# A change to a kernel

A Trainium2 kernel in raw Bass. Each change is traced through the code before it is run; then its result is given, and at the end why.

## The inputs

From the reference program:

~~~python
D_MODEL = 1024
BATCH = 1
SEQ = 256
DEPTH = 1
POOL_WINDOWS = (2, 4, 8, 16)
N_POOL_GROUPS = len(POOL_WINDOWS)
POOL_GROUP_DIM = D_MODEL // 8
POOL_WIDTH = N_POOL_GROUPS * POOL_GROUP_DIM
SSD_WIDTH = D_MODEL
SSD_HEAD_DIM = 64
SSD_HEADS = SSD_WIDTH // SSD_HEAD_DIM
SSD_GROUPS = 2
HEADS_PER_GROUP = SSD_HEADS // SSD_GROUPS
SSD_STATE = 128
SSD_CONV = 4
SSD_CHUNK = 128
CONV_DIM = SSD_WIDTH + 2 * SSD_GROUPS * SSD_STATE
MIX_WIDTH = POOL_WIDTH + SSD_WIDTH
IN_PROJ_DIM = POOL_WIDTH + SSD_WIDTH + CONV_DIM + SSD_HEADS
PEER_HEADS = 8
PEER_TOPK = 16
N_KEYS = 128
N_EXPERTS = N_KEYS * N_KEYS
D_KEY = 256
PEER_BLOCK = 128
N_MOD = 6
EPS = 1e-6
CHUNK = 64
LRU_WIDTH = D_MODEL
LRU_HEADS = 8
LRU_HEAD_DIM = LRU_WIDTH // LRU_HEADS
LRU_CONV = 4
LRU_C = 8.0
CONV_WIDTH = D_MODEL
CONV_GROUPS = 8
CONV_K = 3
N_BRANCHES = 2
IN_COLS = 2 * LRU_WIDTH + 3 * CONV_WIDTH + N_BRANCHES * D_MODEL
PEER_NKEYS = 128
PEER_N = PEER_NKEYS * PEER_NKEYS
PEER_DKEY = 256
def setup_inputs(seed=0):
    out = dict(first_inputs(seed))
    for name, value in second_inputs(seed + 1).items():
        if name != "x":
            out[name + "_2"] = value
    return out
def setup_inputs(seed=0):
    import zlib
    import numpy as np
    out = dict(_drawn_inputs(seed))
    spreads = {}
    factors = {'norm_mix': 2.856,
     'norm_ffn': 3.074,
     'pool_b': 3.633,
     'conv_b': 3.037,
     'ssd_norm': 3.465,
     'conv_a_b_2': 2.71,
     'b_a_2': 41.267,
     'b_x_2': 28.609,
     'final_g_2': 23.828,
     'd_skip': 19.202}
    for name, (base, spread) in spreads.items():
        noise = np.random.default_rng([zlib.crc32(name.encode()), seed]).standard_normal(out[name].shape)
        drawn = base * np.exp(spread * noise) if base else spread * noise
        out[name] = __import__('jax').numpy.asarray(drawn.astype(out[name].dtype))
    for name, factor in factors.items():
        out[name] = (out[name] * factor).astype(out[name].dtype)
    return out
~~~

## The kernel

This version passes the check below. Parts that the changes do not touch are left out, as marked.

~~~python
import numpy as np
import concourse.bass as bass
from concourse import mybir
from contextlib import ExitStack
P = 128
D = 1024
KC = D // P
T = 256
TT = T // P
POOL_W = (2, 4, 8, 16)
NPOOL = len(POOL_W)
UPAD = max(POOL_W)
SSD_TILES = 8
XBC_TILES = 12
HEADS = 16
HPG = 8
HD = 64
CH = 128
# ... lines 19 to 21 left out
PH = 8
LISTS = 2 * PH
# ... lines 24 to 26 left out
RING = 3
# ... lines 28 to 33 left out
COL = {}
# ... lines 35 to 41 left out
def decoder_kernel(nc, A, out):
# ... lines 43 to 50 left out
    with ctx:
# ... lines 52 to 54 left out
        def S(name):
            if name not in sems:
                sems[name] = ctx.enter_context(nc.semaphore(name))
            return sems[name]
# ... lines 59 to 61 left out
        HC = KC // 2
# ... lines 63 to 66 left out
        xT = sb("xT", [P, KC, T])
# ... lines 68 to 84 left out
        PS = [ctx.enter_context(nc.psum_tensor(f"ps{i}", [P, 512], fp32)) for i in range(8)]
# ... lines 86 to 89 left out
        def col(name, i, n=1):
            a = COL[name][0] + i
            return prm[:, a:a + n]
# ... lines 93 to 153 left out
        rg = region(8224, KC, T)
        ig = region(10272, KC, T)
# ... lines 156 to 164 left out
        def add(label, src, width=BLK, split=None):
            blocks.append((label, src, width, split))
# ... lines 167 to 173 stand in the diff
                mark("w_dt")
                add("w_in", A["w_dt"], KC * HEADS)
            add("w_in", A["w_in"][j], split="pool")
        def w_in_block(i):
            return first["w_in"] + i + (i >= XBC_TILES)
# ... lines 179 to 186 left out
        def peer_blocks(l):
# ... lines 188 to 190 left out
            mark(f"keys{l}")
            for j in range(2):
# ... lines 193 to 199 stand in the diff
        for s in range(SECT * KC):
            if s == 3 * KC:
# ... lines 202 to 207 left out
        for m in range(KC):
            add("w_out2", A["w_out2"][m], split="dve")
        peer_blocks(1)
# ... lines 211 to 217 stand in the diff
            return at[0] * at[1] if at else 0
        def more_in(at):
# ... lines 220 to 224 left out
        for _, _, _, who in blocks:
# ... lines 226 to 237 left out
        def wait_parts(eng, n, at=None):
            eng.wait_ge(S(f"low_{blocks[n][3]}"), more(at) + (low_no[n] + 1))
# ... lines 240 to 246 left out
        def make_high(act, m, at=None):
            act.wait_ge(S(f"block_in{slot(m)}"), more_in(at) + 16 * (m // RING + 1))
            if at:
                act.wait_ge(S("block_used"), more(at) + (m - RING + 1))
            elif last_split(m) is not None:
                act.wait_ge(S("block_used"), last_split(m) + 1)
            nc.scalar.activation(ring_hi[:, part_slot(m), :], ring[:, slot(m), :],
                                 ACT.Copy).then_inc(S("high"), 1)
        def make_low(eng, ns, n, at=None):
            eng.wait_ge(S("high"), more(at) + (split_no[n] + 1))
            ns.tensor_tensor(ring_lo[:, part_slot(n), :], ring[:, slot(n), :],
                             ring_hi[:, part_slot(n), :].bitcast(fp32), ALU.subtract)\
                .then_inc(S(f"low_{blocks[n][3]}"), 1)
# ... lines 260 to 263 left out
        def _(sp):
            ADA_Q = 4
            def ada_load(s, k):
                buf = (ada_buf if s < 4 else ada_buf_late)[s % 2]
                w = KC * D // ADA_Q
                sp.dma_start(buf.rearrange("p c n -> p (c n)")[:, k * w:(k + 1) * w],
                             A["w_ada"][s][:, k * w:(k + 1) * w]).then_inc(S(f"ada_in{s % 2}_{k}"), 16)
            sp.dma_start(prm[:, :], A["prm"]).then_inc(S("prm_in"), 16)
            sp.dma_start(cst[:, :], A["cst"]).then_inc(S("cst_in"), 16)
            sp.dma_start(xT[:, :, :], A["xT"]).then_inc(S("x_in"), 16)
# ... lines 274 to 276 left out
            def load(n, src, width):
                wait_slot(sp, n)
                sp.dma_start(ring[:, slot(n), 0:width], src).then_inc(S(f"block_in{slot(n)}"), 16)
            def experts(l):
                def table_load(name, i2, m, at=None):
                    if at:
                        sp.wait_ge(S(f"low_{blocks[m - RING][3]}"), more(at) + (low_no[m - RING] + 1))
                        src = A[f"{name}{l}"][ds(i2, 1), :, :].rearrange("a p n -> (a p) n")
                    else:
                        wait_slot(sp, m)
                        src = A[f"{name}{l}"][i2]
                    sp.dma_start(ring[:, slot(m), :], src).then_inc(S(f"block_in{slot(m)}"), 16)
                def down_loads(p, at=None):
                    for k in range(2):
                        table_load("down", more(at) + (2 * p + k), down_ahead(l, p) + k, at)
                for p in range(4):
                    down_loads(p)
# ... lines 294 to 299 stand in the diff
                    src = A[f"z{l}"][ds(more_pairs(at) + p, 1), :, :].rearrange("a p n -> (a p) n") if at \
                        else A[f"z{l}"][p]
                    sp.dma_start(z_back[p % 3], src).then_inc(S(f"z_in{l}_{p % 3}"), 16)
                def up_loads(p, at=None):
                    for k in range(2):
                        table_load("up", more(at) + (2 * p + k), up_ahead(l, p) + k, at)
# ... lines 306 to 312 stand in the diff
                    up_loads(p)
                    z_load(p + 1)
                with sp.Fori(0, 5) as q:
                    for p in range(3, 9):
                        up_loads(p, (q, 12))
                        if p == 8:
# ... lines 319 to 338 stand in the diff
            n = 0
            while n < len(blocks):
                label, src, width, _ = blocks[n]
# ... lines 342 to 345 left out
                else:
                    load(n, src, width)
                    i = n - first["w_in"] - RING
                    if i == 0:
                        sp.dma_start(inv[:, :, :], A["inv"]).then_inc(S("inv_in"), 16)
                    if 0 <= i < 16 and i % 2 == 0:
                        if i % 8 == 0:
                            sp.wait_ge(S("ada_acc"), i // 8 + 1)
                        ada_load(2 + i // 8, i // 2 % 4)
                    if label == "w_out" and (n - first["w_out"]) % 2 == 1:
                        i = (n - first["w_out"]) // 2
                        if i == 0:
                            sp.wait_ge(S("y_gated"), 1)
                            sp.wait_ge(S("pool_out"), 1)
# ... lines 360 to 362 left out
            sp.dma_start(out, hT[:, :, :]).then_inc(S("out_done"), 16)
            sp.wait_ge(S("out_done"), 16)
        @block.tensor
        def _(pe):
            mm = nc.tensor.matmul
# ... lines 368 to 373 left out
            def ada(s):
                pe.wait_ge(S("ada_acc"), s + 1)
                for j in range(KC):
                    last = mm(PS[7][:, s * KC + j:s * KC + j + 1], ada_acc[:, s % 2, j * P:(j + 1) * P],
                              ones[:, 0:1], start=True, stop=True)
                last.then_inc(S("ada_ps"), 1)
# ... lines 380 to 386 left out
            def split_linear(n, psum, at=None, tag=None):
                wait_parts(pe, n, at)
                for c in range(KC):
                    if tag and c % HC == 0:
                        split_ready(pe, tag, c // HC + 1)
                    last = product(psum, parts(n, c * P, (c + 1) * P), (h_hi[:, c, :], h_lo[:, c, :]),
                                   c == 0, c == KC - 1)
                last.then_inc(S("block_used"), 1)
            def linear(n, psum, src, width=P, chunks=KC):
# ... lines 396 to 399 left out
                last.then_inc(S("block_used"), 1)
# ... lines 401 to 404 left out
            def in_product(i):
                if i >= 3:
                    pe.wait_ge(S("w_in_evac"), i - 2 + (i - 3 >= XBC_TILES))
                split_linear(w_in_block(i), PS[i % 3][:, 0:T], tag="mix" if i == 0 else None)
            for i in range(XBC_TILES):
                in_product(i)
                if i == 10:
                    pe.wait_ge(S("mod_ready"), 2)
                    ada(2)
# ... lines 414 to 421 stand in the diff
                last = nc.tensor.transpose(PS[7][:, P + i * HEADS:P + (i + 1) * HEADS],
# ... lines 423 to 428 left out
            for b in range(4):
                for k in range(4):
                    last = nc.tensor.transpose(PS[3 + b][:, k * P:(k + 1) * P],
# ... lines 432 to 437 stand in the diff
                    k = g * NCH + c
# ... lines 439 to 451 stand in the diff
                    pe.wait_ge(S("ecs_ready"), h - len(ROW_BANKS) + 1)
                mm(PS[ROW_BANKS[h % 4]][:, 0:T], ident[0:HEADS, h:h + 1].to_broadcast([HEADS, P]),
                   dts[0:HEADS, 4, :], start=True, stop=True).then_inc(S("rows_ps"), 1)
            pe.wait_ge(S("xdt_ready"), 4)
            pe.wait_ge(S("btok_ready"), 1)
# ... lines 457 to 508 left out
            def peer(l):
# ... lines 510 to 517 left out
                for half in range(2):
# ... lines 519 to 527 left out
                    last.then_inc(S("block_used"), 1)
                def down_block(m, p, k, at=None):
                    split_linear(m + k, PS[4 + p % 2][:, k * T:(k + 1) * T], at)
                def down_ahead_pair(p, at=None, gate_turn=None):
                    if p >= 2:
                        pe.wait_ge(S(f"act_done{l}"), more_pairs(at) + (p - 1))
                    for k in range(2):
                        if gate_turn is not None:
                            gates(gate_turn + k)
                        down_block(down_ahead(l, p), p, k, at)
                def gates(it):
                    for half in range(2):
                        pe.wait_ge(S(f"onehot{l}"), 2 * it + (half + 1))
                        if not (isinstance(it, int) and it == 0):
                            pe.wait_ge(S(f"g_evac{l}"), 2 * it + (half - 1))
                        for k in range(4):
# ... lines 544 to 565 stand in the diff
                        wait_parts(pe, m + k, at)
                        for tt in range(TT):
                            a = k * T + tt * P
                            for f in range(2):
                                last = product(PS[tt * 2 + f][:, :],
                                               (w_hi[:, p % 2, a:a + P], w_lo[:, p % 2, a:a + P]),
                                               parts(m + k, f * 512, (f + 1) * 512),
                                               start and k == 0, stop and k == 1)
                        last.then_inc(S("block_used"), 1)
                def down(m, p, at=None):
                    pe.wait_ge(S(f"wf_ready{l}"), more_pairs(at) + (p - 1))
                    for k in range(2):
                        down_block(m, p, k, at)
                pe.wait_ge(S(f"pickT_ready{l}"), TT)
                pe.wait_ge(S(f"g_evac{l}"), T // 4)
                for p in range(3):
                    up(up_ahead(l, p), p, start=p == 0)
# ... lines 583 to 609 stand in the diff
                        last.then_inc(S(f"yT_ps{l}"), 1)
            peer(0)
# ... lines 612 to 634 stand in the diff
                    pe.wait_ge(S("w_out2_evac"), m - 3)
                split_linear(first["w_out2"] + m, PS[m % 4][:, 0:T], tag="merged" if m == 0 else None)
            peer(1)
            norm_sum("fin")
# ... lines 639 to 645 stand in the diff
                        .then_inc(S("sq_ready"), 1)
                act.wait_ge(S("sumsq"), NORMS.index(tag) + 1)
                A_(rstd, PS[bank][:, 0:T], ACT.Sqrt, bias=epsc[:, 0:1], scale=1.0 / D).then_inc(S("rms"), 1)
            def split_h(tag, src):
                for f in range(2):
                    normed(act, tag, f + 1)
# ... lines 652 to 659 stand in the diff
                    evac(j)
            act.wait_ge(S("prm_in"), 16)
            A_(cact[:, :], col("c", 0, 8), ACT.Silu).then_inc(S("cact_ready"), 1)
# ... lines 663 to 668 stand in the diff
                src = PS[i % 3][:, 0:T]
                if i < 12:
                    A_(xbc_in[:, i, TAPS - 1:], src, ACT.Copy).then_inc(S("w_in_evac"), 1)
                elif i < 16:
                    A_(u_pad[:, i - 12, UPAD:], src, ACT.Copy).then_inc(S("w_in_evac"), 1)
                else:
                    A_(zs[:, i - 16, :], src, ACT.Silu).then_inc(S("w_in_evac"), 1)
                if i == 11:
                    act.wait_ge(S("block_used"), first["w_dt"] + 1)
                    A_(dts[0:HEADS, 0, :], PS[5][0:HEADS, 0:T], ACT.Identity,
                       bias=prm[0:HEADS, COL["dt_bias"][0]:COL["dt_bias"][0] + 1]).then_inc(S("w_in_evac"), 1)
                    act.wait_ge(S("w_in_evac"), 13)
                    A_(dts[0:HEADS, 1, :], dts[0:HEADS, 0, :], ACT.Abs).then_inc(S("dt_abs"), 1)
                    act.wait_ge(S("dt_abs"), 1)
                    A_(dts[0:HEADS, 1, :], dts[0:HEADS, 1, :], ACT.Exp, scale=-1.0).then_inc(S("dt_exp"), 1)
                    A_(lru_s[0:HEADS, 0, 0:1], prm[0:HEADS, COL["a_log"][0]:COL["a_log"][0] + 1], ACT.Exp)\
                        .then_inc(S("alog_exp"), 1)
                if i == 14:
                    act.wait_ge(S("dt_1pe"), 1)
                    A_(dts[0:HEADS, 3, :], dts[0:HEADS, 2, :], ACT.Ln).then_inc(S("dt_ln"), 1)
                if i == 16:
                    act.wait_ge(S("conv_ready"), 1)
                    A_(xbc[:, :, :], xbc[:, :, :], ACT.Silu).then_inc(S("xbc_ready"), 1)
                if i == 17:
                    act.wait_ge(S("acs_ready"), 1)
                    A_(dts[0:HEADS, 5, 0:CH], dts[0:HEADS, 4, 0:CH], ACT.Exp, scale=-1.0,
                       bias=dts[0:HEADS, 4, CH - 1:CH]).then_inc(S("dte_ready"), 1)
                if i == 20:
                    act.wait_ge(S("btok_ps"), 1)
# ... lines 698 to 710 stand in the diff
            act.wait_ge(S("st_ps"), 1)
            A_(stT[:, 0:512], PS[4][:, :], ACT.Copy)
            A_(stT[:, 512:1024], PS[5][:, :], ACT.Copy).then_inc(S("st_ready"), 1)
            act.wait_ge(S("tok_ready"), 1)
            for h in range(HEADS):
# ... lines 716 to 719 left out
                A_(ecs[:, h % 2, :], PS[ROW_BANKS[h % 4]][:, CH:2 * CH], ACT.Exp).then_inc(S("ecs_ready"), 1)
                for c in range(NCH):
                    last = A_(dec[:, h % 2, c * CH:(c + 1) * CH], seg[:, h % 2, c * CH:(c + 1) * CH], ACT.Exp,
                              bias=tok[:, 2 + c, h:h + 1])
                last.then_inc(S("dec_ready"), 1)
# ... lines 725 to 736 stand in the diff
                        for q in range(2):
                            i = half * 8 + q * 4
                            last = A_(sc[:, tt, i:i + 4, :],
# ... lines 740 to 745 stand in the diff
                        if gate_turn is not None:
                            gates(gate_turn + k)
                        make_high(act, m + RING + k, at)
                    act.wait_ge(S("block_used"), more(at) + (m + 2))
                    if p >= 2:
                        act.wait_ge(S(f"z_out{l}_{p % 2}"), 8 * more_pairs(at) + 16 * (p // 2))
                    A_(wf[:, p % 2, :], PS[4 + p % 2][:, :], gelu).then_inc(S(f"act_done{l}"), 1)
                    act.wait_ge(S(f"act_done{l}"), more_pairs(at) + (p + 1))
                    dst = A[f"z{l}"][ds(more_pairs(at) + p, 1), :, :].rearrange("a p n -> (a p) n") if at \
                        else A[f"z{l}"][p]
                    act.dma_start(dst, wf[:, p % 2, :]).then_inc(S(f"z_out{l}_{p % 2}"), 16)
                def gates(it):
                    for half in range(2):
                        act.wait_ge(S(f"g_ps{l}"), 2 * it + (half + 1))
                        t0 = it * 8 + half * 4
# ... lines 761 to 768 stand in the diff
                    for p in range(6, 12):
                        ahead_pair(p, (q, 12))
# ... lines 771 to 781 stand in the diff
                        act.wait_ge(S("block_used"), more(at) + used)
                    A_(w_hi[:, p % 2, :], wf[:, p % 2, :], ACT.Copy).then_inc(S(f"w_high{l}"), 1)
                def up_pair(p, at=None, following=True):
                    m = up_ahead(l, p)
                    if following:
# ... lines 787 to 802 stand in the diff
                    make_high(act, m + 4, at)
                    apply_gelu(m, p + 1, at)
# ... lines 805 to 808 left out
                    for k in (6, 7, 8):
                        make_high(act, m + k, at)
                    apply_gelu(m + 4, p + 2, at)
# ... lines 812 to 835 stand in the diff
            act.wait_ge(S("lam_abs"), 1)
            A_(lru_s[:, 1, :], lru_s[:, 1, :], ACT.Exp, scale=-1.0).then_inc(S("lam_exp"), 1)
            act.wait_ge(S("lam_1pe"), 1)
# ... lines 839 to 847 stand in the diff
                    for k in range(KC):
                        if k % 4 == 3:
# ... lines 850 to 864 stand in the diff
                if s == 4 * KC:
                    act.wait_ge(S("lam_ready"), 1)
                    act.wait_ge(S("gate_evac"), KC)
# ... lines 868 to 873 left out
                if s == 5 * KC:
                    act.wait_ge(S("mult_sq"), 1)
                    A_(th[:, :, :], th[:, :, :], ACT.Sqrt).then_inc(S("mult_ready"), 1)
                A_(dst, src, fn).then_inc(S("in2_evac"), 1)
# ... lines 878 to 884 stand in the diff
            counts = {}
            def link(ins, signal="dve_chain", by=1):
                counts[signal] = counts.get(signal, 0) + by
                ins.then_inc(S(signal), by)
                dve.wait_ge(S(signal), counts[signal])
            TTn, TS, STT = v.tensor_tensor, v.tensor_scalar, v.scalar_tensor_tensor
            def norm_dve(tag, src, dst, scale, shift=None):
                dve.wait_ge(S("rms"), NORMS.index(tag) + 1)
                link(v.reciprocal(rstd, rstd))
                for f in range(2):
                    half = range(f * HC, (f + 1) * HC)
# ... lines 896 to 902 left out
            def split_low(tag, src):
                for f in range(2):
                    half = slice(f * HC, (f + 1) * HC)
# ... lines 906 to 908 left out
            def ada(s):
                for k in range(4):
                    ada_piece(s, k)
# ... lines 912 to 990 left out
            link(v.tensor_copy(tok[:, 4, :], tok_ps[:, 4 * HEADS:5 * HEADS]), "tok_ready")
# ... lines 992 to 1038 left out
            for m in range(KC):
# ... lines 1040 to 1042 left out
                dve.wait_ge(S("block_used"), first["w_out"] + 2 * m + 2)
# ... lines 1044 to 1046 left out
            def top16(src, src2, vals, idx, rows, finish):
# ... lines 1048 to 1057 left out
                link(last)
                for r in rows:
# ... lines 1060 to 1070 stand in the diff
                    top16(lambda r: sc[:, tt, r, :], lambda r: sc2[:, tt, r, :], lambda r: vv[:, tt, r, :],
                          lambda r: ii[:, tt, r, :], range(LISTS), "dve_chain")
# ... lines 1073 to 1131 left out
                def low(m, at=None):
                    make_low(dve, v, m, at)
# ... lines 1134 to 1138 left out
                def weigh_back(p, at=None):
                    in_loop = 32 * at[0] if at else 0
                    dve.wait_ge(S(f"z_in{l}_{p % 3}"), in_loop + 16 * (p // 3 + 1))
                    weigh(p, z_back[p % 3], at)
                def weigh_bank(p, at=None):
                    dve.wait_ge(S(f"act_done{l}"), more_pairs(at) + (p + 1))
                    weigh(p, PS[4 + p % 2][:, :], at)
                def weights_low(p, at=None):
                    dve.wait_ge(S(f"w_high{l}"), more_pairs(at) + (p + 1))
# ... lines 1148 to 1159 stand in the diff
                        weigh_back(p + 1, at)
                        weights_low(p + 1, at)
                    low(m + RING, at)
                    low(m + RING + 1, at)
                for p in range(3):
                    up_pair(p)
# ... lines 1166 to 1172 stand in the diff
                    low(m + 4, at)
                    weigh_bank(p + 1, at)
# ... lines 1175 to 1178 left out
                    for k in (6, 7, 8):
                        low(m + k, at)
                    weigh_bank(p + 2, at)
# ... lines 1182 to 1202 stand in the diff
                            src = PS[4 + tt * 2 + q][:, k * P:(k + 1) * P]
                            if l == 0:
# ... lines 1205 to 1211 stand in the diff
            split_low("mix2", hT[:, :, :])
            v.memset(xa[:, :, 0:TAPS - 1], 0.0)
# ... lines 1214 to 1235 left out
            dve.wait_ge(S("in2_evac"), KC)
# ... lines 1237 to 1249 left out
            dve.wait_ge(S("in2_evac"), 5 * KC)
            link(TTn(cbv[:, :, TAPS_B - 1:], cbv[:, :, TAPS_B - 1:], vb[:, :, :], ALU.mult))
            link(conv(rg, cbv, "conv_b_w", None, TAPS_B))
# ... lines 1253 to 1266 stand in the diff
                dve.wait_ge(S("block_used"), first["w_out2"] + m + 1)
                TTn(xT[:, m, :], PS[m % 4][:, 0:T], xT[:, m, :], ALU.add).then_inc(S("w_out2_evac"), 1)
# ... lines 1269 to 1272 left out
        def _(pool):
# ... lines 1274 to 1278 left out
            g_ = nc.gpsimd
            n = 0
            def link(ins):
                nonlocal n
                n += 1
                ins.then_inc(S("pool_chain"), 1)
                pool.wait_ge(S("pool_chain"), n)
            for g, w in enumerate(POOL_W):
                cur, half = u_pad[:, g, :], 0
                step = 1
                while step < w:
                    dst = p_sum[:, half, :]
                    link(g_.tensor_tensor(dst[:, UPAD:], cur[:, UPAD:], cur[:, UPAD - step:UPAD - step + T], ALU.add))
                    cur, half, step = dst, 1 - half, step * 2
# ... lines 1293 to 1298 left out
            def peer(l):
                normed(pool, f"ffn{l}")
                pool.dma_start(A["x_spill"], xT[:, :, :]).then_inc(S(f"x_out{l}"), 16)
                for p in range(4):
                    for k in range(2):
                        make_low(pool, g_, down_ahead(l, p) + k)
                with pool.Fori(0, 5) as q:
# ... lines 1306 to 1311 stand in the diff
            peer(1)
def _chunks(w, n):
# ... lines 1314 to 1317 left out
def kernel(**inputs):
    import concourse.bacc as bacc
    from concourse.bass_utils import run_bass_kernel_spmd
    I = {k: np.asarray(v) for k, v in inputs.items()}
# ... lines 1322 to 1344 left out
    w_in2 = I["w_in_2"][0].reshape(D, 7, D)[:, [0, 5, 6, 2, 4, 3, 1]].reshape(D, 7 * D)
    keys0 = np.stack([I["sub_keys1"][0], I["sub_keys2"][0]], axis=1)
    keys1 = I["peer_subkeys_2"][0]
    def down(t):
        return np.ascontiguousarray(t.reshape(NKEYS, NKEYS, KC, P).transpose(1, 3, 2, 0)).reshape(NKEYS, P, D)
    def up(t):
        return np.ascontiguousarray(t.reshape(NKEYS, NKEYS, D).transpose(1, 0, 2))
# ... lines 1352 to 1384 left out
~~~

## The check

Each version is built for the chip and then run in the instruction-level simulator with its race detector on. The run must end, and the outputs must be finite and agree with the reference within bounds. A version can fail by a data race, a semaphore race, a deadlock, NaN or inf, wrong values, a read of memory that it has not written, or a refusal by the build. The simulator fills memory that was never written with NaN and refuses most reads of bytes that still belong to an earlier tile. The race detector takes semaphore waits and drains, with what follows from them, as order. Queue order serves between TensorE's matmuls and transposes, except in the row-tile case below; on another engine it does not order a compute instruction's write after an earlier compute instruction's read, whatever the distance. It also counts as data races, when nothing orders them, two engines on one PSUM bank and 32-partition quadrant, reads included; two matmuls from different row tiles of one tiling mode into one bank and quadrant; and two Pool instructions in which different Q7 cores both read or both write the same 16 partitions, the cores being counted from each operand's start partition. A wait on an engine's compute instruction covers its earlier compute instructions. Most reads of SBUF or PSUM bytes last written under another tensor's name are refused, padding included.

## Change 1, to the kernel above

~~~diff
--- before.py
+++ after.py
@@ -167,7 +167,7 @@
         first = {}
         def mark(label):
             first[label] = len(blocks)
-        AHEAD, AHEAD_TOP = 34, 18
+        AHEAD, AHEAD_TOP = 36, 19
         mark("w_in")
         for j in [*range(12, 24), *range(0, 12)]:
             if j == 0:
@@ -193,7 +193,7 @@
                 add("keys", A[f"keys{l}"][:, j * BLK:(j + 1) * BLK])
             mark(f"exp{l}")
             for i in range(4 * PAIRS):
-                add("exp", None, split="pool" if i < 2 * AHEAD else "dve")
+                add("exp", None, split="pool" if i < 2 * AHEAD + 2 else "dve")
         peer_blocks(0)
         mark("w_in2")
         SECT = 7
@@ -211,7 +211,7 @@
         def down_ahead(l, p):
             return first[f"exp{l}"] + 2 * p
         def up_ahead(l, p):
-            return first[f"exp{l}"] + 2 * AHEAD + 2 * p
+            return first[f"exp{l}"] + 2 * AHEAD + 2 + 2 * p
         def turn_block(l, s):
             return first[f"exp{l}"] + 4 * AHEAD + 2 + 8 * s
         def more(at):
@@ -294,6 +294,8 @@
                 with sp.Fori(0, 5) as q:
                     for p in range(4, 10):
                         down_loads(p, (q, 12))
+                for p in range(34, AHEAD + 1):
+                    down_loads(p)
                 def z_load(p, at=None):
                     if p >= 3:
                         sp.wait_ge(S(f"wf_ready{l}"), more_pairs(at) + (p - 2))
@@ -306,7 +308,7 @@
                 up_loads(0)
                 sp.wait_ge(S(f"g_ps{l}"), T // 4)
                 for k in range(2):
-                    sp.wait_ge(S(f"z_out{l}_{k}"), 16 * AHEAD_TOP // 2)
+                    sp.wait_ge(S(f"z_out{l}_{k}"), 16 * (AHEAD_TOP // 2))
                 z_load(0)
                 z_load(1)
                 for p in range(1, 3):
@@ -319,20 +321,23 @@
                             for k in range(2):
                                 sp.wait_ge(S(f"z_out{l}_{k}"), 16 * AHEAD // 2)
                         z_load(p + 1, (q, 12))
-                up_loads(AHEAD - 1)
+                for p in range(33, AHEAD):
+                    up_loads(p)
+                    if p + 1 < AHEAD:
+                        z_load(p + 1)
                 table = [("down", 2), ("down", 3), ("up", 0), ("up", 1), ("down", 4), ("down", 5), ("up", 2), ("up", 3)]
                 def turn_loads(s, q=None, rows=range(8)):
                     for k, (name, add_i) in enumerate([table[r] for r in rows]):
                         i2 = 2 * AHEAD + 4 * s + add_i
                         table_load(name, 12 * q + i2 if q is not None else i2, turn_block(l, s) + k,
                                    (q, 24) if q is not None else None)
-                for k in range(2):
-                    table_load("down", 2 * AHEAD + k, turn_block(l, 0) - 2 + k)
                 turn_loads(0)
                 turn_loads(1)
-                with sp.Fori(0, 4) as q:
+                with sp.Fori(0, 3) as q:
                     for r in range(3):
                         turn_loads(2 + r, q)
+                turn_loads(11)
+                turn_loads(12)
                 turn_loads(TURNS - 1, rows=(0, 1, 2, 3, 6, 7))
                 sp.wait_ge(S(f"wf_ready{l}"), AHEAD)
                 sp.dma_start(xT[:, :, :], A["x_spill"]).then_inc(S(f"x_back{l}"), 16)
@@ -414,8 +419,6 @@
             linear(first["w_dt"], PS[5][0:HEADS, 0:T], hT, width=HEADS)
             for i in range(XBC_TILES, XBC_TILES + 8):
                 in_product(i)
-                if i == 18:
-                    ada(3)
             pe.wait_ge(S("acs_ready"), 1)
             pe.wait_ge(S("dte_ready"), 1)
             for i, (row, c) in enumerate([(2, 0), (2, 1), (4, 0), (4, 1), (5, 0)]):
@@ -432,6 +435,10 @@
                                                xbc[:, (b % 2) * 4 + k, (b // 2) * CH:(b // 2 + 1) * CH], ident)
                 last.then_inc(S("xtok_ps"), 1)
             in_product(20)
+            pe.wait_ge(S("tok_ready"), 1)
+            pe.wait_ge(S("btok_ready"), 1)
+            ada(3)
+            in_product(21)
             pe.wait_ge(S("xdt_ready"), 1)
             for g in range(2):
                 for c in range(NCH):
@@ -439,13 +446,12 @@
                     last = mm(PS[3][:, k * P:(k + 1) * P], xbc[:, 8 + g, c * CH:(c + 1) * CH],
                               xbc[:, 10 + g, c * CH:(c + 1) * CH], start=True, stop=True)
             last.then_inc(S("cb_ps"), 1)
-            in_product(21)
+            in_product(22)
             pe.wait_ge(S("btok_ready"), 1)
             pe.wait_ge(S("xdte_ready"), 1)
             for g in range(2):
                 last = mm(PS[4 + g][:, :], btok[:, g, :], xdte[:, g * 512:(g + 1) * 512], start=True, stop=True)
             last.then_inc(S("st_ps"), 1)
-            in_product(22)
             in_product(23)
             def head_rows(h):
                 if h >= len(ROW_BANKS):
@@ -544,22 +550,27 @@
                             last = mm(PS[half][:, k * P:(k + 1) * P], onehot[0][half][:, k * P:(k + 1) * P],
                                       onehot[1][half][:, k * P:(k + 1) * P], start=True, stop=True)
                         last.then_inc(S(f"g_ps{l}"), 1)
-                pe.wait_ge(S(f"sc_ready{l}"), 2)
+                pe.wait_ge(S(f"sc_ready{l}"), 1)
                 for p in range(6):
                     down_ahead_pair(p)
                 with pe.Fori(0, 2) as q:
                     for p in range(6, 12):
                         down_ahead_pair(p, (q, 12))
+                down_ahead_pair(AHEAD_TOP - 1)
+                pe.wait_ge(S(f"sc_ready{l}"), 2)
                 for tt in range(TT):
                     pe.wait_ge(S(f"pick_ready{l}"), tt + 1)
                     for k in range(3):
                         last = nc.tensor.transpose(PS[2 + tt][:, k * P:(k + 1) * P], pick[:, tt, k, :], ident)
                     last.then_inc(S(f"pickT_ps{l}"), 1)
-                for p in range(AHEAD_TOP, AHEAD_TOP + 4):
-                    down_ahead_pair(p, None, 2 * (p - AHEAD_TOP))
+                down_ahead_pair(AHEAD_TOP)
+                p0 = AHEAD_TOP + 1
+                for p in range(p0, p0 + 4):
+                    down_ahead_pair(p, None, 2 * (p - p0))
                 with pe.Fori(0, 2) as q:
-                    for p in range(AHEAD_TOP + 4, AHEAD_TOP + 10):
-                        down_ahead_pair(p, (q, 12), 12 * q + 2 * (p - AHEAD_TOP))
+                    for p in range(p0 + 4, p0 + 10):
+                        down_ahead_pair(p, (q, 12), 12 * q + 2 * (p - p0))
+                down_ahead_pair(AHEAD)
                 def up(m, p, at=None, start=False, stop=False):
                     pe.wait_ge(S(f"w_ready{l}"), more_pairs(at) + (p + 1))
                     for k in range(2):
@@ -583,27 +594,28 @@
                 with pe.Fori(0, 5) as q:
                     for p in range(3, 9):
                         up(up_ahead(l, p), p, (q, 12))
-                up(up_ahead(l, AHEAD - 1), AHEAD - 1)
+                for p in range(33, AHEAD):
+                    up(up_ahead(l, p), p)
                 def turn(s, at=None):
                     m, p = turn_block(l, s), AHEAD + 2 * s
                     down(m, p + 1, at)
                     up(m + 2, p, at)
                     down(m + 4, p + 2, at)
                     up(m + 6, p + 1, at)
-                pe.wait_ge(S(f"act_done{l}"), AHEAD)
-                down(turn_block(l, 0) - 2, AHEAD)
                 turn(0)
                 turn(1)
-                with pe.Fori(0, 4) as q:
+                with pe.Fori(0, 3) as q:
                     for r in range(3):
                         turn(2 + r, (q, 24))
+                turn(11)
+                turn(12)
                 m = turn_block(l, TURNS - 1)
                 down(m, PAIRS - 1)
                 up(m + 2, PAIRS - 2)
                 up(m + 4, PAIRS - 1, stop=True)
-                for tt in range(TT):
-                    pe.wait_ge(S(f"ytok_ready{l}"), 2 * tt + 2)
-                    for q in range(2):
+                for q in range(2):
+                    for tt in range(TT):
+                        pe.wait_ge(S(f"ytok_ready{l}"), 2 * q + tt + 1)
                         for k in range(4):
                             last = nc.tensor.transpose(PS[4 + tt * 2 + q][:, k * P:(k + 1) * P],
                                                        ytok[:, tt, (q * 4 + k) * P:(q * 4 + k + 1) * P], ident)
@@ -612,23 +624,23 @@
             norm_sum("final")
             norm_sum("mix2")
             for s in range(SECT * KC):
-                if s >= 7:
-                    pe.wait_ge(S("in2_evac"), s - 6)
+                if s >= 4:
+                    pe.wait_ge(S("in2_evac"), s - 3)
                 if s == 3 * KC:
                     n = first["gates2"]
                     pe.wait_ge(S("xc_ready"), 1)
                     for j in range(KC):
                         if j % 4 == 0:
                             full(pe, n + j // 4)
-                        if j:
-                            pe.wait_ge(S("gate_evac"), j)
+                        if j >= 4:
+                            pe.wait_ge(S("gate_evac"), j - 3)
                         for k in range(2):
-                            last = mm(PS[7][:, k * T:(k + 1) * T],
+                            last = mm(PS[4 + j % 4][:, k * T:(k + 1) * T],
                                       ring[:, slot(n + j // 4), (j % 4 * 2 + k) * P:(j % 4 * 2 + k + 1) * P],
                                       xc[:, j, :], start=True, stop=True)
                         last.then_inc(S("block_used" if j % 4 == 3 else "gate_ps"), 1)
                 n = (first["w_in2"] if s < 3 * KC else first["w_in2b"] - 3 * KC) + s
-                split_linear(n, PS[s % 7][:, 0:T], tag="mix2" if s == 0 else None)
+                split_linear(n, PS[s % 4][:, 0:T], tag="mix2" if s == 0 else None)
             pe.wait_ge(S("in2_evac"), SECT * KC)
             for m in range(KC):
                 if m >= 4:
@@ -639,7 +651,10 @@
         @block.scalar
         def _(act):
             A_ = nc.scalar.activation
-            def norm_act(tag, src, sem, val, bank=4):
+            def norm_act(tag, src, sem, val, bank=4, first_blocks=None):
+                if first_blocks is not None:
+                    for k in range(RING):
+                        make_high(act, first_blocks + k)
                 act.wait_ge(S(sem), val)
                 for f in range(2):
                     A_(sq[:, f * HC:(f + 1) * HC, :], src[:, f * HC:(f + 1) * HC, :], ACT.Square)\
@@ -652,8 +667,6 @@
                     A_(h_hi[:, f * HC:(f + 1) * HC, :], src[:, f * HC:(f + 1) * HC, :], ACT.Copy)\
                         .then_inc(S("h_high"), 1)
             def highs(n, count, evac):
-                for j in range(min(RING, count)):
-                    make_high(act, n + j)
                 for j in range(count):
                     if j + RING < count:
                         make_high(act, n + j + RING)
@@ -663,6 +676,8 @@
             act.wait_ge(S("eps_ready"), 1)
             norm_act("mix", xT[:, :, :], "x_in", 16)
             act.wait_ge(S("pads_ready"), 1)
+            for i in range(RING):
+                make_high(act, w_in_block(i))
             split_h("mix", hT[:, :, :])
             def evac_in(i):
                 act.wait_ge(S("block_used"), w_in_block(i) + 1)
@@ -698,13 +713,11 @@
                     act.wait_ge(S("tok_ready"), 1)
                     A_(btok[:, :, :], PS[7][:, 2 * P:4 * P].rearrange("p (g n) -> p g n", g=2), ACT.Copy)\
                         .then_inc(S("btok_ready"), 1)
-            for i in range(RING):
-                make_high(act, w_in_block(i))
             for i in range(24):
                 if i + RING < 24:
                     make_high(act, w_in_block(i + RING))
                 evac_in(i)
-                if i == 21:
+                if i == 22:
                     act.wait_ge(S("cb_ps"), 1)
                     A_(cbt[:, :, :], PS[3][:, :].rearrange("p (g n) -> p g n", g=2), ACT.Copy)\
                         .then_inc(S("cb_ready"), 1)
@@ -725,12 +738,13 @@
             norm_act("ssd", mixT[:, NPOOL:, :], "y_gated", 1, bank=6)
             def peer(l, x_sem, x_val):
                 gelu = ACT.Gelu if l == 0 else ACT.Gelu_apprx_tanh
-                norm_act(f"ffn{l}", xT[:, :, :], x_sem, x_val)
+                norm_act(f"ffn{l}", xT[:, :, :], x_sem, x_val, first_blocks=first[f"wq{l}"])
                 split_h(f"ffn{l}", hT[:, :, :])
                 def evac_q(j):
                     act.wait_ge(S("block_used"), first[f"wq{l}"] + j + 1)
                     A_(qT[:, j, :], PS[j % 4][:, 0:T], ACT.Copy).then_inc(S(f"q_evac{l}"), 1)
                 highs(first[f"wq{l}"], LISTS, evac_q)
+                make_high(act, down_ahead(l, 0))
                 for half in range(2):
                     act.wait_ge(S("block_used"), first[f"keys{l}"] + half + 1)
                     for tt in range(TT):
@@ -740,6 +754,7 @@
                                       PS[(1 - tt) * 4 + half * 2 + q][:, :].rearrange("p (a n) -> p a n", a=4),
                                       ACT.Copy)
                     last.then_inc(S(f"sc_ready{l}"), 1)
+                    make_high(act, down_ahead(l, 0) + 1 + half)
                 def ahead_pair(p, at=None, gate_turn=None):
                     m = down_ahead(l, p)
                     for k in range(2):
@@ -761,8 +776,6 @@
                         dst = G[:, :, t0:t0 + 4] if isinstance(it, int) else G[:, :, ds(t0, 4)]
                         A_(dst, PS[half][:, :].rearrange("p (t i) -> p i t", t=4), ACT.Copy)\
                             .then_inc(S(f"g_evac{l}"), 1)
-                for k in range(RING):
-                    make_high(act, down_ahead(l, 0) + k)
                 for p in range(6):
                     ahead_pair(p)
                 with act.Fori(0, 2) as q:
@@ -771,11 +784,14 @@
                 for tt in range(TT):
                     act.wait_ge(S(f"gate_sub{l}"), tt + 1)
                     A_(tv[:, tt, :, :], tv[:, tt, :, :], ACT.Exp).then_inc(S(f"gate_exp{l}"), 1)
-                for p in range(AHEAD_TOP, AHEAD_TOP + 4):
-                    ahead_pair(p, None, 2 * (p - AHEAD_TOP))
+                ahead_pair(AHEAD_TOP - 1)
+                ahead_pair(AHEAD_TOP)
+                p0 = AHEAD_TOP + 1
+                for p in range(p0, p0 + 4):
+                    ahead_pair(p, None, 2 * (p - p0))
                 with act.Fori(0, 2) as q:
-                    for p in range(AHEAD_TOP + 4, AHEAD_TOP + 10):
-                        ahead_pair(p, (q, 12), 12 * q + 2 * (p - AHEAD_TOP))
+                    for p in range(p0 + 4, p0 + 10):
+                        ahead_pair(p, (q, 12), 12 * q + 2 * (p - p0))
                 def weights_high(p, at=None, used=None):
                     act.wait_ge(S(f"wf_ready{l}"), more_pairs(at) + (p + 1))
                     if used is not None:
@@ -787,16 +803,21 @@
                         weights_high(p + 1, at, used=m)
                     for k in range(2):
                         make_high(act, m + RING + k, at)
+                def apply_gelu(m, p, at=None):
+                    act.wait_ge(S("block_used"), more(at) + (m + 2))
+                    A_(PS[4 + p % 2][:, :], PS[4 + p % 2][:, :], gelu).then_inc(S(f"act_done{l}"), 1)
+                m = down_ahead(l, AHEAD)
                 weights_high(0)
+                make_high(act, m + RING)
+                make_high(act, m + RING + 1)
+                apply_gelu(m, AHEAD)
                 for p in range(3):
                     up_pair(p)
                 with act.Fori(0, 5) as q:
                     for p in range(3, 9):
                         up_pair(p, (q, 12))
-                up_pair(AHEAD - 1, following=False)
-                def apply_gelu(m, p, at=None):
-                    act.wait_ge(S("block_used"), more(at) + (m + 2))
-                    A_(PS[4 + p % 2][:, :], PS[4 + p % 2][:, :], gelu).then_inc(S(f"act_done{l}"), 1)
+                for p in range(33, AHEAD):
+                    up_pair(p, following=p + 1 < AHEAD)
                 def turn(s, at=None):
                     m, p = turn_block(l, s), AHEAD + 2 * s
                     make_high(act, m + 3, at)
@@ -812,24 +833,22 @@
                     make_high(act, m + 9, at)
                     weights_high(p + 2, at)
                     make_high(act, m + 10, at)
-                m = turn_block(l, 0)
-                make_high(act, m + 1)
-                make_high(act, m + 2)
-                apply_gelu(m - 2, AHEAD)
                 weights_high(AHEAD)
                 turn(0)
                 turn(1)
-                with act.Fori(0, 4) as q:
+                with act.Fori(0, 3) as q:
                     for r in range(3):
                         turn(2 + r, (q, 24))
+                turn(11)
+                turn(12)
                 turn(TURNS - 1)
                 act.wait_ge(S("block_used"), turn_block(l, TURNS - 1) + 6)
-                for tt in range(TT):
-                    for f in range(2):
+                for f in range(2):
+                    for tt in range(TT):
                         A_(ytok[:, tt, f * 512:(f + 1) * 512], PS[tt * 2 + f][:, :], ACT.Copy)\
                             .then_inc(S(f"ytok_ready{l}"), 1)
             peer(0, "w_out_evac", KC)
-            norm_act("final", xT[:, :, :], "x_peer0", 1)
+            norm_act("final", xT[:, :, :], "x_peer0", 2, first_blocks=first["w_in2"])
             norm_act("mix2", xT[:, :, :], "norm_done", 2 * NORMED.index("final") + 2)
             split_h("mix2", hT[:, :, :])
             A_(lru_s[:, 1, :], col("lam", 0, 8), ACT.Abs).then_inc(S("lam_abs"), 1)
@@ -839,9 +858,9 @@
             A_(lru_s[:, 3, :], lru_s[:, 2, :], ACT.Ln).then_inc(S("lam_ln"), 1)
             act.wait_ge(S("pads2_ready"), 1)
             def w_in2_block(s):
+                if s >= SECT * KC:
+                    return first["w_out2"] + s - SECT * KC
                 return (first["w_in2"] if s < 3 * KC else first["w_in2b"] - 3 * KC) + s
-            for s in range(RING):
-                make_high(act, w_in2_block(s))
             for s in range(SECT * KC):
                 sec, j = s // KC, s % KC
                 if s == 3 * KC:
@@ -850,15 +869,15 @@
                             act.wait_ge(S("block_used"), first["gates2"] + k // 4 + 1)
                         else:
                             act.wait_ge(S("gate_ps"), k - k // 4 + 1)
-                        A_(rg[:, k, :], PS[7][:, 0:T], ACT.Sigmoid, bias=col("b_a", k))
-                        A_(ig[:, k, :], PS[7][:, T:2 * T], ACT.Sigmoid, bias=col("b_x", k))\
+                        A_(rg[:, k, :], PS[4 + k % 4][:, 0:T], ACT.Sigmoid, bias=col("b_a", k))
+                        A_(ig[:, k, :], PS[4 + k % 4][:, T:2 * T], ACT.Sigmoid, bias=col("b_x", k))\
                             .then_inc(S("gate_evac"), 1)
                     make_high(act, w_in2_block(s + 1))
                     make_high(act, w_in2_block(s + 2))
-                if s + RING < SECT * KC and s not in (3 * KC - 2, 3 * KC - 1):
+                if s not in (3 * KC - 2, 3 * KC - 1):
                     make_high(act, w_in2_block(s + RING))
                 act.wait_ge(S("block_used"), w_in2_block(s) + 1)
-                src = PS[s % 7][:, 0:T]
+                src = PS[s % 4][:, 0:T]
                 dst, fn = [(xa[:, j, TAPS - 1:], ACT.Copy), (sma[:, j, :], ACT.Sigmoid), (smb[:, j, :], ACT.Sigmoid),
                            (vb[:, j, :], ACT.Copy), (cbv[:, j, TAPS_B - 1:], ACT.Copy), (bb[:, j, :], ACT.Copy),
                            (gg[:, j, :], ACT.Gelu_apprx_tanh)][sec]
@@ -878,7 +897,7 @@
             split_h("merged", gg[:, :, :])
             highs(first["w_out2"], KC, lambda j: None)
             peer(1, "w_out2_evac", KC)
-            norm_act("fin", xT[:, :, :], "x_peer1", 1)
+            norm_act("fin", xT[:, :, :], "x_peer1", 2)
         @block.vector
         def _(dve):
             v = nc.vector
@@ -1060,11 +1079,13 @@
                     last = v.max_index(idx(r)[:, 8:16], vals(r)[:, 8:16], src2(r))
                 link(last, finish)
             def peer(l, scale, shift):
+                for j in range(RING):
+                    make_low(dve, v, first[f"wq{l}"] + j)
                 norm_dve(f"ffn{l}", xT[:, :, :], hT[:, :, :], scale, shift)
                 if l == 0:
                     ada_out(5)
                 split_low(f"ffn{l}", hT[:, :, :])
-                for j in range(LISTS):
+                for j in range(RING, LISTS):
                     make_low(dve, v, first[f"wq{l}"] + j)
                 dve.wait_ge(S(f"sc_ready{l}"), 2)
                 for tt in range(TT):
@@ -1148,12 +1169,12 @@
                     TTn(w_lo[:, p % 2, :], wf[:, p % 2, :], w_hi[:, p % 2, :].bitcast(fp32), ALU.subtract)\
                         .then_inc(S(f"w_ready{l}"), 1)
                 dve.wait_ge(S(f"g_evac{l}"), T // 4)
-                for k in range(2):
-                    dve.wait_ge(S(f"z_out{l}_{k}"), 16 * AHEAD // 2)
+                dve.wait_ge(S(f"z_out{l}_0"), 16 * AHEAD // 2)
+                weigh_back(0)
+                weights_low(0)
                 for k in range(RING):
                     low(up_ahead(l, 0) + k)
-                weigh_back(0)
-                weights_low(0)
+                dve.wait_ge(S(f"z_out{l}_1"), 16 * AHEAD // 2)
                 def up_pair(p, at=None, following=True):
                     m = up_ahead(l, p)
                     if following:
@@ -1166,7 +1187,8 @@
                 with dve.Fori(0, 5) as q:
                     for p in range(3, 9):
                         up_pair(p, (q, 12))
-                up_pair(AHEAD - 1, following=False)
+                for p in range(33, AHEAD):
+                    up_pair(p, following=p + 1 < AHEAD)
                 def turn(s, at=None):
                     m, p = turn_block(l, s), AHEAD + 2 * s
                     low(m + 3, at)
@@ -1182,21 +1204,20 @@
                     low(m + 9, at)
                     weights_low(p + 2, at)
                     low(m + 10, at)
-                m = turn_block(l, 0)
-                low(m + 1)
-                low(m + 2)
                 weigh_bank(AHEAD)
                 weights_low(AHEAD)
                 turn(0)
                 turn(1)
-                with dve.Fori(0, 4) as q:
+                with dve.Fori(0, 3) as q:
                     for r in range(3):
                         turn(2 + r, (q, 24))
+                turn(11)
+                turn(12)
                 turn(TURNS - 1)
                 dve.wait_ge(S(f"x_back{l}"), 16)
-                for tt in range(TT):
-                    for q in range(2):
-                        dve.wait_ge(S(f"yT_ps{l}"), tt * 2 + q + 1)
+                for q in range(2):
+                    for tt in range(TT):
+                        dve.wait_ge(S(f"yT_ps{l}"), q * 2 + tt + 1)
                         for k in range(4):
                             c = q * 4 + k
                             d = xT[:, c, tt * P:(tt + 1) * P]
@@ -1205,7 +1226,8 @@
                                 last = STT(d, src, mod[:, 5 * KC + c:5 * KC + c + 1], d, ALU.mult, ALU.add)
                             else:
                                 last = TTn(d, src, d, ALU.add)
-                link(last, f"x_peer{l}")
+                    last.then_inc(S(f"x_peer{l}"), 1)
+                dve.wait_ge(S(f"x_peer{l}"), 2)
             peer(0, lambda c: mod[:, 4 * KC + c:4 * KC + c + 1], lambda c: mod[:, 3 * KC + c:3 * KC + c + 1])
             norm_dve("final", xT[:, :, :], xT[:, :, :], lambda c: col("norm_final", c))
             norm_dve("mix2", xT[:, :, :], hT[:, :, :], lambda c: col("norm1", c))
@@ -1253,14 +1275,14 @@
             link(TTn(rg[:, :, :], rg[:, :, :], smb[:, :, :], ALU.mult))
             dve.wait_ge(S("in2_evac"), 6 * KC)
             link(TTn(rg[:, :, :], rg[:, :, :], bb[:, :, :], ALU.mult))
+            for m in range(RING):
+                make_low(dve, v, first["w_out2"] + m)
             dve.wait_ge(S("in2_evac"), 7 * KC)
             link(TTn(gg[:, :, :], gg[:, :, :], hs[:, :, :], ALU.mult))
             for f in range(2):
                 half = slice(f * HC, (f + 1) * HC)
                 link(TTn(gg[:, half, :], gg[:, half, :], rg[:, half, :], ALU.add), "norm_done")
             split_low("merged", gg[:, :, :])
-            for m in range(RING):
-                make_low(dve, v, first["w_out2"] + m)
             for m in range(KC):
                 if m + RING < KC:
                     make_low(dve, v, first["w_out2"] + m + RING)
@@ -1306,6 +1328,9 @@
                     for p in range(4, 10):
                         for k in range(2):
                             make_low(pool, g_, down_ahead(l, p) + k, (q, 12))
+                for p in range(34, AHEAD + 1):
+                    for k in range(2):
+                        make_low(pool, g_, down_ahead(l, p) + k)
             peer(0)
             for s in range(SECT * KC):
                 make_low(pool, nc.gpsimd, (first["w_in2"] if s < 3 * KC else first["w_in2b"] - 3 * KC) + s)
~~~

### Trace

Step 1. Hunks in order.
- AHEAD 34→36, AHEAD_TOP 18→19.
- Two more `exp` blocks go to Pool, and `up_ahead` shifts by 2.
- SP: extra `down_loads`, floor in the `z_out` wait, tail `up_loads`/`z_load`, turn loop 4→3 plus turns 11 and 12.
- PE: `ada(3)` (PS[7]) moves after `in_product(20)`; `in_product(21)` and `(22)` move earlier.
- PE peer: `sc_ready` wait 2→1, new pair schedule, output transposes reordered (PS[4..7]).
- PE w_in2: banks `s % 4`, gates on PS[4..7].
- ACT: first `make_high` calls move into `norm_act` or earlier; `cb_ps` read moves to i==22; expert schedule; `ytok` order; gate banks; w_out2 highs.
- DVE: early lows, split `z_out` waits, turn schedule, `x_peer` counts 2, w_out2 lows earlier.
- Pool: lows for pairs 34..36.

Step 2. Block layout. The downs take 2*36+2 = 74 blocks (0..73, pairs 0..36). The ups take 74..145. `turn_block(0)` = 4*36+2 = 146. With 256 blocks in all (128 keys in two tables), the last turn has 6 blocks and starts at 250 = 146+8*13, so 14 turns. TURNS is defined in lines left out; as (64−36)/2 it is 14. Turns run 0, 1, then 3*3 = 2..10, 11, 12, 13. Rows of turn 13: i2 = 124, downs 126 and 127, ups 124..127. Nothing is missing or doubled. Pool lows cover pairs 0..3, 4..33 and 34..36, which is 74 blocks and equals the split boundary.

Step 3. Ahead pairs. PE runs 0..5, 6..17, 18, 19, 20..23, 24..35, 36. ACT runs the same to 35, then gelu for 36. Gate turns 2*(p−20) run 0..31, which is 64 halves = T//4. Loop trip q=1, p=29 gives 12+18 = 30, then 31. The `z_out` wait for pair 24 is 16*12 = 192, twelve earlier even stores. All agree.

Step 4. Can pair 0 start on `sc_ready` 1? Pairs use PS[4] and PS[5]. Score half 0 is in `(1 - tt) * 4 + q`: PS[4], PS[5], PS[0], PS[1], all read before the first increment. Half 1 is in PS[6], PS[7], PS[2], PS[3]. The pick transposes write PS[2 + tt] only after the added `pe.wait_ge(S(f"sc_ready{l}"), 2)`. Gates use PS[0] and PS[1]. No bank is shared early.

Step 5. Does pair 18 before the pick transposes form a cycle, with ACT in the `gate_sub` wait? Blocks 36 and 37 get their highs from ACT pairs 16 and 17, and `act_done` 17 comes from pair 16. PE therefore passes without ACT's exps. Pair 19 needs high 39 from ACT pair 18, which follows exps that depend on DVE alone in the printed lines. No cycle.

Step 6. Early highs for exp 0..2. Each waits for wq 13..15 to be used; loads of exp 1 and 2 take the slots of keys 0 and 1. ACT makes high 1 after waiting for keys 0 and high 2 after keys 1, so the waits point backwards only.

Step 7. Hand-over to the ups. ACT pair 35 makes highs 73 and 74. Then `weights_high(0)` waits for `wf_ready` 1, from DVE `weigh_back(0)`, which needs `z_in` and `z_out_0` ≥ 288. SP issues `z_load(0)` after 64 `g_ps` and 144 per parity, all met by then. Highs 75 and 76 need blocks 72 and 73 used (PE pair 36, whose `act_done` 35 is met) and loads behind Pool lows 72 and 73. DVE then makes lows 74..76. Wf[0] was last stored by pair 34, the 18th even store: 288. Wf[1] is protected by the later `z_out_1` wait before `weigh_back(1)`. The 144 wait covers z pairs 0..17; the wait at p==8 asks for 288 before z 9 is loaded. The z chain ends at 35 with `z_in` 16*12. No early DRAM read appears.

Step 8. Pair 36 stays in PS[4] through the ups. The next PS[4] write is pair 38, behind `wf_ready` 37, which is `weigh_bank(36)`. Pair 37 on PS[5] waits for `wf_ready` 36, behind pair 35's store and reload. Removing `act_done` AHEAD from PE therefore leaves no open reader. Is w_hi[0] free for `weights_high(36)`, which has no `used`? `up_pair(35)` makes highs 147 and 148, waiting for `block_used` 145 and 146, beyond up 34. Turn 0 continues at high 149, so the dropped m+1, m+2 are exactly those two. SP loads 146..148 behind lows 143..145, made by `up_pair(33)` and `(34)`; no loop of waits.

Step 9. Output order. ACT increments `ytok_ready` in f, tt order; PE waits for 2q+tt+1; DVE waits for `yT_ps` q*2+tt+1. They match. `last.then_inc` stands inside the q loop, so `x_peer` reaches 2, and both ACT waits and DVE's own wait ask for 2. The second increment covers all earlier DVE writes.

Step 10. w_in2 banks. PE s=4 waits for `in2_evac` 1, the reader of PS[0]; ACT uses the same `s % 4`. Gate j=4 reuses PS[4] after `gate_evac` 1; k=4 waits for `gate_ps` 4, which j=4 gives because j=3 signalled `block_used`. The gate increment is on the second read. Highs at s=53..55 reach w_out2 0..2 while w_in2 53..55 are waited for, as in any middle trip. DVE's earlier lows wait only for these, and ACT for s=48..55 shows no DVE wait. `highs` now starts at j+3 for every caller, and each caller's first three are made elsewhere.

Step 11. First highs inside `norm_act`. For ffn0 they need wq 0..2 loaded, behind w_out use and DVE evacuation, which precede DVE's early lows. For "final" they need exp 253..255 used, already waited for. For ffn1 they need w_out2 5..7, whose lows and evacuations DVE does before entering `peer(1)`. High order stays block order, so `split_no` counts hold.

Step 12. `ada(3)` on PS[7]. The bank also holds the tok and btok transposes. PE waits for `tok_ready` (DVE read) and `btok_ready` (ACT read) first. Waiting for `btok_ready` after `in_product(20)`: ACT's i==20 needs block 20 used, `btok_ps` and `tok_ready`, all before. The Trainium skill says any two engines on one bank and quadrant collide even on different columns, so DVE's reads of the ada columns matter; those, and DVE's place for the `ada_ps` waits, are in lines left out. Nothing printed puts a wait for `ada_ps` 4 before `tok_ready`.

Step 13. `cb_ps`, `in_product(22)` and `in_product(23)`. `cb_ps` is signalled before `in_product(22)`, and ACT reads PS[3] after evacuating 22. `in_product(22)` waits for `w_in_evac` 21, the evacuation of 19; `in_product(23)` waits for 22, the evacuation of 20. The wait for `xdte_ready` comes after `in_product(22)` and does not hold back `cb_ready`. PS[3] is still behind `xdt_ready`.

Step 14. Weighing. No printed line yields a fault. The riskiest new access is pair 36 kept in PS[4], closed by `pe.wait_ge(S(f"wf_ready{l}"), more_pairs(at) + (p - 1))`. The remaining doubt is the unseen DVE handling of `ada_ps` beside PS[7]. The forecast is that this version passes.

Verdict before the run: it passes the check (chance of passing: 77 in 100).

### Result

The version passed the check.

## Why change 1 passed

A near version failed with a data race:

~~~text
PsumBankConflict: PSUM bank conflict (core 0): DVE READ(ps7) and the earlier PE WRITE(ps7) both use PSUM bank 7, partitions 0-31, and nothing orders them: the earlier instruction is PE instruction #575 and engine DVE is only synchronized with PE instructions through #527.
Prior Instruction I-2295 :  PE Matmult out=[dt.float32@ps7_set+31:[[512, 128], [1, 1]]] in=[dt.float32@cst_set+128:[[512, 128], [1, 1]], dt.float32@arena_set+18304:[[32768, 128], [1, 128]]] start_tensor_calc=True stop_tensor_calc=True tile_size=(128, 128) tile_position=(0, 0)  update:S[ada_ps]++1
[cut]
~~~

From that version to this one:

~~~diff
--- before.py
+++ after.py
@@ -436,4 +436,6 @@
                 last.then_inc(S("xtok_ps"), 1)
             in_product(20)
+            pe.wait_ge(S("tok_ready"), 1)
+            pe.wait_ge(S("btok_ready"), 1)
             ada(3)
             in_product(21)
@@ -1327,4 +1329,7 @@
                         for k in range(2):
                             make_low(pool, g_, down_ahead(l, p) + k, (q, 12))
+                for p in range(34, AHEAD + 1):
+                    for k in range(2):
+                        make_low(pool, g_, down_ahead(l, p) + k)
             peer(0)
             for s in range(SECT * KC):
~~~

The tightest place is `ada(3)`, moved to follow `in_product(20)`. It writes `PS[7]`, the bank that also holds the transposes read as `tok_ps` and the btok transposes.

In the kernel before the change `ada(3)` stood at `if i == 18:`, ahead of those transposes in PE order. A DVE wait on a transpose therefore covered the ada matmuls too, as a wait on an engine's compute instruction covers its earlier compute instructions. After the move that cover is gone.

The lines that replace it are `pe.wait_ge(S("tok_ready"), 1)` and `pe.wait_ge(S("btok_ready"), 1)`. The first follows the printed DVE copy from `tok_ps`. The second follows the ACT copy from `PS[7][:, 2 * P:4 * P]`.

The near version lacks both. Its message names a DVE read of ps7 and PE instruction #575, a write at offset 31 that updates `ada_ps`. `s * KC + j` with s = 3 and j = 7 gives 31, so it is the last matmul of `ada(3)`. DVE was synchronized with PE only through #527. The DVE reader is likely one of the `tok_ps` copies; the message does not print it.

Different columns do not help: the PSUM skill page and the check both count bank and 32-partition quadrant. The page measured such overlaps as a hardware error on trn2. The near version also ran without `btok_ready`, but the printed part of its message names no ACT collision.

The trace in hindsight. Step 12 decided it: it named the shared `PS[7]` and the two waits. It left the DVE reads of the ada columns open, since those lines are left out; the pass reports no fault there in the simulator.

Step 14 called pair 36 in `PS[4]` "the riskiest new access"; the near version broke at `PS[7]` instead.

Step 1 is false in "Two more `exp` blocks go to Pool, and `up_ahead` shifts by 2". AHEAD also grew, so the Pool split goes from 2*34 = 68 to 2*36+2 = 74, six more, and `up_ahead` shifts from 68 to 74, by 6. Step 2 uses the right 74. Step 2 took TURNS, defined in left-out lines, as 14.

To carry over. When a matmul moves past other work in the same PSUM bank, list the other engines' accesses to that bank which its old place in TensorE order covered, and check that something still orders each against the new place: a wait on that access's semaphore before the matmul, say, or the other engine's own wait for the moved matmul.
